# A change to a kernel

A Trainium2 kernel in raw Bass. Each change is traced through the code before it is run; then its result is given, and at the end why.

## The inputs

From the reference program:

~~~python
D_MODEL = 1024
BATCH = 1
SEQ = 256
DEPTH = 2
HEAD_DIM = 64
N_MIX_HEADS = D_MODEL // HEAD_DIM
A_Q_HEADS = N_MIX_HEADS // 2
A_KV_HEADS = 2
B_Q_HEADS = N_MIX_HEADS - A_Q_HEADS
B_KV_HEADS = 2
MIX_WIDTH = (A_Q_HEADS + B_Q_HEADS) * HEAD_DIM
QA_W = A_Q_HEADS * HEAD_DIM
KVA_W = A_KV_HEADS * HEAD_DIM
QB_W = B_Q_HEADS * HEAD_DIM
KVB_W = B_KV_HEADS * HEAD_DIM
IN_WIDTH = QA_W + 2 * KVA_W + QB_W + 2 * KVB_W
SPLITS = [QA_W, QA_W + KVA_W, QA_W + 2 * KVA_W, QA_W + 2 * KVA_W + QB_W,
          QA_W + 2 * KVA_W + QB_W + KVB_W]
BLOCK = 128
WINDOW = 128
GRID_W = 64
ROPE_THETA = 10000.0
ROPE_FREQS = HEAD_DIM // 4
PEER_HEADS = 8
PEER_NKEYS = 128
PEER_EXPERTS = PEER_NKEYS * PEER_NKEYS
PEER_DKEY = 256
PEER_TOPK = 16
PEER_CHUNK = 128
DEEPNORM_ALPHA = (2.0 * DEPTH) ** 0.25
DEEPNORM_BETA = (8.0 * DEPTH) ** -0.25
LN_EPS = 1e-5
RMS_EPS = 1e-6
NEG_INF = -1e30
DEPTH_2 = 1
MEM_LEN = 256
CONV_WIDTH = D_MODEL // 2
CONV_K = 3
ATT_HEADS = 8
KV_GROUPS = 2
def setup_inputs(seed=0):
    out = dict(first_inputs(seed))
    for name, value in second_inputs(seed + 1).items():
        if name != "x":
            out[name + "_2"] = value
    return out
def setup_inputs(seed=0):
    import zlib
    import numpy as np
    out = dict(_drawn_inputs(seed))
    spreads = {}
    factors = {'qn_g': 8.0,
     'kn_g': 7.188,
     'sink': 8.0,
     'gn_a_g': 3.714,
     'gn_b_g': 5.013,
     'pe_kc_2': 7.963}
    for name, (base, spread) in spreads.items():
        noise = np.random.default_rng([zlib.crc32(name.encode()), seed]).standard_normal(out[name].shape)
        drawn = base * np.exp(spread * noise) if base else spread * noise
        out[name] = __import__('jax').numpy.asarray(drawn.astype(out[name].dtype))
    for name, factor in factors.items():
        out[name] = (out[name] * factor).astype(out[name].dtype)
    return out
~~~

## The kernel

This version passes the check below. Parts that the changes do not touch are left out, as marked.

~~~python
import math
import numpy as np
import concourse.bass as bass
from concourse import mybir
from contextlib import ExitStack
P = 128
D = 1024
S = 256
DEPTH = 2
KB = D // P
TT = S // P
HD = 64
CW = 256
CHUNK = KB * CW
N_IN, N_O, N_WQ = 6, 4, 8
# ... lines 16 to 21 stand in the diff
PH, TOPK = 8, 16
N_CONV, N_PROJ2 = 6, 6
# ... lines 24 to 32 left out
TAIL = 26624
SQ = 0.125
PERM = [0, 4, 1, 5, 2, 6, 3, 7]
def build(nc, A, out):
    F32, U32, I32, F32R = mybir.dt.float32, mybir.dt.uint32, mybir.dt.int32, mybir.dt.float32r
    ALU, ACT, AX = mybir.AluOpType, mybir.ActivationFunctionType, mybir.AxisListType
    MUL, ADD, SUB, MAX = ALU.mult, ALU.add, ALU.subtract, ALU.max
    ctx = ExitStack()
    with ctx:
        def sb(name, shape, dt=F32):
            return ctx.enter_context(nc.sbuf_tensor(name, shape, dt))
        def sem(name):
            return ctx.enter_context(nc.semaphore(name))
        arena = sb("arena", [P, ARENA])
        def region(off, *shape):
            n = int(np.prod(shape))
            assert off + n <= ARENA
            v = arena[:, off:off + n]
            if len(shape) == 2:
                v = v.rearrange("p (a b) -> p a b", a=shape[0])
            if len(shape) == 3:
                v = v.rearrange("p (a b c) -> p a b c", a=shape[0], b=shape[1])
            if len(shape) == 4:
                v = v.rearrange("p (a b c d) -> p a b c d", a=shape[0], b=shape[1], c=shape[2])
            return v
        ring = sb("ring", [P, 2, CHUNK])
        h = sb("h", [P, TT, D])
        wh = sb("wh", [P, 4, QW], F32R)
        wl = sb("wl", [P, 4, QW], F32R)
        xh = sb("xh", [P, KB, S], F32R)
        xl = sb("xl", [P, KB, S], F32R)
# ... lines 64 to 78 left out
        mv = sb("mv", [P, TT, 2])
        ve = sb("ve", [P, 2 * TT * 8])
        rstd = sb("rstd", [P, 2 * TT * 8])
# ... lines 82 to 99 left out
        gsm = sb("gsm", [P, TT * PH])
        ohA = gains0[:, 0, :].rearrange("p (s n k) -> p s n k", s=2, n=4)
# ... lines 102 to 107 stand in the diff
        def ps2(s):
            return PS[:, 2 * s:2 * s + 2, :].rearrange("p a b -> p (a b)")
        acc = PS[:, 4:8, :].rearrange("p (t c) n -> p t (c n)", t=TT)
        chunk_in = [sem(f"chunk_in{s}") for s in (0, 1)]
        high_ready = [sem(f"high_ready{q}") for q in range(4)]
        parts_ready = [sem(f"parts_ready{q}") for q in range(4)]
        parts_free = [sem(f"parts_free{q}") for q in range(4)]
        xh_ready = [sem(f"xh_ready{s}") for s in (0, 1)]
        chunk_free = [sem(f"chunk_free{s}") for s in (0, 1)]
        act_full = [sem(f"act_full{s}") for s in range(4)]
        dve_full = [sem(f"dve_full{s}") for s in range(4)]
        slot_free = [sem(f"slot_free{s}") for s in range(4)]
        src_ready = sem("src_ready")
# ... lines 121 to 123 left out
        var_ready = sem("var_ready")
        rstd_ready = sem("rstd_ready")
# ... lines 126 to 133 left out
        mem_free = sem("mem_free")
# ... lines 135 to 152 left out
        wst_used = [sem(f"wst_used{s}") for s in (0, 1)]
# ... lines 154 to 159 stand in the diff
        kb_ready = sem("kb_ready")
# ... lines 161 to 166 left out
        dve_own, act_own, pool_own = sem("dve_own"), sem("act_own"), sem("pool_own")
        proj = region(0, TT, 1536)
        qkr = region(3072, TT, 640)
        tmp1 = region(28672, TT, D)
        tmp2 = region(30720, TT, D)
# ... lines 172 to 213 left out
        ss = region(16030, S)
# ... lines 215 to 221 stand in the diff
        vx = region(8192, TT, D)
# ... lines 223 to 238 left out
        def _(sp):
            def stream(src, n):
                with sp.Fori(0, n // 2) as i:
                    for s in (0, 1):
# ... lines 243 to 248 stand in the diff
                dst = (gains0, gains1, gains2)[at + block2 * at]
                for i, g in enumerate(rows):
                    sp.dma_start(dst[:, i, 0:g.shape[-1]],
                                 g.partition_broadcast(P)).then_inc(gain_in[2 * at + i], 16)
# ... lines 253 to 269 stand in the diff
                    sp.wait_ge(chunk_free[s], 2)
                    sp.sem_inc(chunk_free[s], -2)
                    sp.dma_start(ring[:, s, :], A["peer_u"][l, c]).then_inc(chunk_in[s], 16)
                def load_v(c, s):
                    sp.wait_ge(chunk_free[s], 2)
                    sp.sem_inc(chunk_free[s], -2)
                    sp.dma_start(ring[:, s, :], A["peer_v"][l, c]).then_inc(chunk_in[s], 16)
# ... lines 277 to 317 left out
            for i, (dst, src) in enumerate((
                    (causal[:, :, :], A["c_causal"]), (cmpbias[:, :, :], A["c_cmpbias"]),
                    (cmpmask[:, :, :], A["c_cmpmask"]), (hmask[:, :], A["c_hmask"]),
                    (peT[:, :, :], A["pe_2"]), (convw[:, :, :], A["conv_2"]),
                    (w2k[:, :, :, :], A["w2_2"]), (invf[:, :], A["c_invf"].partition_broadcast(P)))):
                sp.dma_start(dst, src).then_inc(consts_in[i], 16)
            sp.dma_start(pos_f[:, :].bitcast(I32), A["pos_2"]).then_inc(consts_in[8], 16)
            stream(lambda c: A["w_in_2"][2 + c], N_CONV + N_PROJ2 - 2)
# ... lines 326 to 335 stand in the diff
            stream(lambda c: A["w_gate_up_2"][c], NFB)
            gain(0, A["norm_ffn_post_2"])
            stream(lambda c: A["w_down_2"][c], NFB // 2 - 1)
            sp.wait_ge(chunk_free[0], 2)
            sp.sem_inc(chunk_free[0], -2)
            sp.dma_start(ring[:, 0, :], A["w_down_2"][NFB // 2 - 1]).then_inc(chunk_in[0], 16)
# ... lines 342 to 346 left out
        def _(pool):
            def own(ins):
                ins.then_inc(pool_own, 1)
                pool.wait_ge(pool_own, 1)
                pool.sem_inc(pool_own, -1)
# ... lines 352 to 364 left out
            def power(n, at=0):
                pool.wait_ge(var_ready, 1)
                pool.sem_inc(var_ready, -1)
                pool.tensor_tensor(rstd[:, at:at + n], ve[:, at:at + n], mhalf[:, :].to_broadcast([P, n]),
                                   ALU.pow).then_inc(rstd_ready, 1)
            power(TT)
            def low_parts(n):
                def chunk(s):
                    for q in range(3):
                        pool.wait_ge(high_ready[q], 1)
                        pool.sem_inc(high_ready[q], -1)
                        pool.tensor_tensor(wl[:, q, :], ring[:, s, q * QW:(q + 1) * QW],
                                           wh[:, q, :].bitcast(F32), SUB).then_inc(
                                               parts_ready[q] if q < 2 else pool_own, 1)
                    pool.wait_ge(pool_own, 1)
                    pool.sem_inc(pool_own, -1)
                    pool.sem_inc(parts_ready[2], 1)
                    pool.sem_inc(chunk_free[s], 1)
                with pool.Fori(0, n // 2):
                    for s in (0, 1):
# ... lines 385 to 392 stand in the diff
                pool.wait_ge(rope_in, 16)
                pool.sem_inc(rope_in, -16)
                for t in range(TT):
                    x = proj[:, t, 0:640].rearrange("p (h d) -> p h d", d=HD)
# ... lines 397 to 402 left out
                    rope(pool, own, x, qkr[:, t, :].rearrange("p (h d) -> p h d", d=HD),
                         ropeA[:, 0, t, :], ropeA[:, 1, t, :], 2, 16,
                         tmp2[:, 0, 0:640].rearrange("p (h d) -> p h d", d=HD),
# ... lines 406 to 412 stand in the diff
                low_parts(N_WQ)
                pool.sem_inc(pool_lows_done, 1)
                with pool.Fori(0, N_ROUTE // 2):
                    for s in (0, 1):
                        for q in (0, 2):
                            pool.wait_ge(high_ready[q], 1)
                            pool.sem_inc(high_ready[q], -1)
                            pool.tensor_tensor(wl[:, q, :], ring[:, s, q * QW:(q + 1) * QW],
                                               wh[:, q, :].bitcast(F32), SUB).then_inc(
# ... lines 422 to 424 left out
                        pool.sem_inc(parts_ready[2], 1)
                        pool.sem_inc(chunk_free[s], 1)
                pool.sem_inc(pool_lows_done, 1)
# ... lines 428 to 444 stand in the diff
            low_parts(NFB)
            low_parts(NFB // 2)
            power(TT)
        @block.tensor
        def _(pe):
# ... lines 450 to 452 left out
            def transposes(s, full, pairs):
                pe.wait_ge(slot_free[s], 1)
                pe.sem_inc(slot_free[s], -1)
                for dst, src in pairs:
                    n = src.shape[0]
                    last = pe.transpose(dst, src, ident[0:n, 0:n])
                last.then_inc(full[s], 1)
            def to_xT(src):
                for t in range(TT):
                    pe.wait_ge(src_ready, 1)
                    pe.sem_inc(src_ready, -1)
                    transposes(t, act_full, [(ps2(t)[:, k * P:(k + 1) * P], src[:, t, k * P:(k + 1) * P])
                                             for k in range(KB)])
                evacuated()
            def rows_by_chunk(s, full, width=CW):
# ... lines 468 to 481 left out
            def chunk_by_cols(s, full):
                pe.wait_ge(slot_free[s], 1)
                pe.sem_inc(slot_free[s], -1)
                for q in range(4):
# ... lines 486 to 493 left out
                    if q < 3:
                        last.then_inc(parts_free[q], 1)
                last.then_inc(full[s], 1)
            def loop2(n, f, *a):
                with pe.Fori(0, n // 2):
                    for s in (0, 1):
                        f(s, *a)
            def weigh(begin=False, end=False):
                for j in range(2):
                    pe.wait_ge(wst_ready[j], 1)
                    pe.sem_inc(wst_ready[j], -1)
                    for c in range(2):
                        q = 2 * j + c
                        pe.wait_ge(parts_ready[q], 1)
                        pe.sem_inc(parts_ready[q], -1)
                        for t in range(TT):
                            for i, (x, w) in enumerate(((0, wh), (0, wl), (1, wh))):
                                last = pe.matmul(acc[:, t, c * 512:(c + 1) * 512],
                                                 wst[x][:, j, t * P:(t + 1) * P], w[:, q, :],
                                                 start=begin and j + i == 0, stop=end and j == 1 and i == 2)
# ... lines 514 to 520 stand in the diff
                    pe.sem_inc(slot_free[s], -1)
                    for r in range(4):
                        prods = score(u, r)
                        for i, (a, b) in enumerate(prods):
                            last = pe.matmul(ps2(s)[:, r * S:(r + 1) * S], a, b, start=i == 0,
                                             stop=i == len(prods) - 1)
                    last.then_inc(dve_full[s], 1)
                def turned(u):
                    pe.wait_ge(probs_ready, 1)
                    pe.sem_inc(probs_ready, -1)
                    transposes(2, act_full, [(ps2(2)[:, i * P:(i + 1) * P],
                                              prb[:, u % 2, i // 2, (i % 2) * P:(i % 2 + 1) * P])
# ... lines 533 to 538 stand in the diff
                    if second:
# ... lines 540 to 549 stand in the diff
                        for o, v in value(u, r):
                            for st in range(TT):
                                last = pe.matmul(o, prT[:, u % 2, 2 * r + st, :], v(st), start=st == 0,
                                                 stop=st == TT - 1)
                    last.then_inc(dve_full[3], 1)
                    if second:
                        evacuated()
# ... lines 557 to 563 stand in the diff
                    for t in range(TT):
                        transposes(t, act_full, [(ps2(t)[:, j * P:(j + 1) * P], src[:, t, j * P:(j + 1) * P])
                                                 for j in range(5)])
                def turn_global():
# ... lines 568 to 570 left out
                pe.wait_ge(src_ready, 1)
                pe.sem_inc(src_ready, -1)
# ... lines 573 to 576 left out
                def score(u, r):
                    ab, g, t = 1 - u // 4, u // 2 % 2, u % 2
                    rows = slice(HD * g, HD * g + HD)
                    return [(qkT[rows, ab, r, t * P:(t + 1) * P], qkT[rows, ab, 4, :])]
# ... lines 581 to 587 stand in the diff
                pe.wait_ge(keys_in, 16)
                def key_scores(c, s):
# ... lines 590 to 596 left out
                    last.then_inc(act_full[1], 1)
# ... lines 598 to 732 left out
            pe.wait_ge(src_ready, 1)
            pe.sem_inc(src_ready, -1)
# ... lines 735 to 739 left out
            def score2(u, r):
                w, g, t = u // 4, u // 2 % 2, u % 2
                rows = slice(HD * g, HD * g + HD)
# ... lines 743 to 747 left out
            for t in range(TT):
                pe.wait_ge(src_ready, 1)
                pe.sem_inc(src_ready, -1)
                transposes(t, act_full, [(ps2(t)[:, k * P:(k + 1) * P], o_all[:, t, k * P:(k + 1) * P])
                                         for k in range(4)])
            evacuated()
# ... lines 754 to 763 stand in the diff
                pe.wait_ge(slot_free[t], 1)
                return [(PS[:, 2 * t, r:r + 1], lambda st: ones[:, 0:1]),
                        (ps2(3)[:, r * S:(r + 1) * S], lambda st: vx[:, st, r * S:(r + 1) * S])]
            attention(TT, score3, value3)
# ... lines 768 to 777 left out
        def _(act):
            def high(s, q):
                if q == 0:
                    act.wait_ge(chunk_in[s], 16)
                    act.sem_inc(chunk_in[s], -16)
                act.wait_ge(parts_free[q], 1)
                act.sem_inc(parts_free[q], -1)
                act.activation(wh[:, q, :], ring[:, s, q * QW:(q + 1) * QW], ACT.Copy).then_inc(high_ready[q], 1)
            def high_parts(n, between=None, result=None, peel=0, late=None):
                for q in range(4):
                    high(0, q)
                if between:
                    between()
                def chunk(c, s, later=True):
                    for q in range(3):
                        high(s, q)
                    if result:
                        result(c - 1, 1 - s)
                    high(s, 3)
                    if late and later:
                        late(c - 2, s)
                if peel:
                    chunk(1, 1, False)
                    chunk(2, 0)
                if n > 2:
                    with act.Fori(peel, (n - 1) // 2) as i:
                        chunk(2 * i + 1, 1)
                        chunk(2 * i + 2, 0)
                if n % 2 == 0:
                    chunk(n - 1, 1)
                if result:
                    result(n - 1, (n - 1) % 2)
                if late:
                    late(n - 2, n % 2)
                    late(n - 1, 1 - n % 2)
            def evac(s, dst, src, parts=None):
                act.wait_ge(act_full[s], 1)
                act.sem_inc(act_full[s], -1)
# ... lines 816 to 831 stand in the diff
                    raw = scale(u)
                    for r in range(4):
                        src = shf[:, u % 2, r, :] if raw is None else ps2(u % 2)[:, r * S:(r + 1) * S]
                        last = act.activation(prb[:, u % 2, r, :], src, ACT.Exp, scale=raw or 1.0,
                                              bias=mxn[:, u % 2, r:r + 1])
                    if raw is None:
                        last.then_inc(probs_ready, 1)
                    else:
                        last.then_inc(act_own, 1)
                        act.wait_ge(act_own, 1)
                        act.sem_inc(act_own, -1)
                        act.sem_inc(probs_ready, 1)
                        act.sem_inc(slot_free[u % 2], 1)
                    if sink(u):
                        act.wait_ge(sinkarg_ready, 1)
# ... lines 847 to 852 stand in the diff
                        exps(u + 1)
                    evac(2, prT[:, u % 2, :, :], ps2(2).rearrange("p (a b) -> p a b", a=8))
                    if half:
# ... lines 856 to 874 stand in the diff
                    act.sem_inc(act_full[1], -1)
                    act.wait_ge(scores_used, 1)
                    act.sem_inc(scores_used, -1)
                    act.activation(scc[s][:, :, :], PS[:, 2, :].rearrange("p (a n) -> p a n", a=4),
                                   ACT.Copy).then_inc(act_own, 1)
                    act.wait_ge(act_own, 1)
                    act.sem_inc(act_own, -1)
# ... lines 882 to 884 left out
                def expert(c, s, j, first=False, kept=False):
                    act.wait_ge(act_full[j], 1)
                    act.sem_inc(act_full[j], -1)
                    act.sem_inc(parts_free[2 * j + 1], 1)
# ... lines 889 to 986 left out
            for kv in range(2):
                act.wait_ge(act_full[kv], 1)
                act.sem_inc(act_full[kv], -1)
                act.sem_inc(chunk_free[1], 2)
# ... lines 991 to 997 left out
            act.wait_ge(act_full[0], 1)
            act.sem_inc(act_full[0], -1)
            act.activation(kcT[0:HD, 0:NCMP], PS[0:HD, 0, 0:NCMP], ACT.Copy)
            act.activation(kcT[HD:P, NCMP:2 * NCMP], PS[HD:P, 0, 0:NCMP], ACT.Copy).then_inc(slot_free[0], 1)
# ... lines 1002 to 1004 left out
            evac(0, prT_c[0:120, :, :], PS[0:120, 0, 0:2 * P].rearrange("p (t n) -> p t n", t=TT))
            act.wait_ge(var2_ready, 1)
            act.sem_inc(var2_ready, -1)
            act.activation(ss[:, :], ss[:, :], ACT.Sqrt).then_inc(std2_ready, 1)
# ... lines 1009 to 1016 stand in the diff
                act.wait_ge(act_full[s], 1)
                act.sem_inc(act_full[s], -1)
                act.sem_inc(parts_free[3], 1)
# ... lines 1020 to 1025 left out
        def _(dve):
            def own(ins):
                ins.then_inc(dve_own, 1)
                dve.wait_ge(dve_own, 1)
                dve.sem_inc(dve_own, -1)
            def bc(ap, *shape):
                return ap.to_broadcast([P, *shape])
            def power(n, scale, eps, sums):
                dve.tensor_scalar(ve[:, 0:n], sums, scale, eps, MUL, ADD).then_inc(var_ready, 1)
                dve.wait_ge(rstd_ready, 1)
                dve.sem_inc(rstd_ready, -1)
# ... lines 1037 to 1059 left out
            def rms_norm(src, dst, at, width=D, ready=True):
                for t in range(TT):
                    dve.tensor_tensor_reduce(out=tmp2[:, t, 0:width], in0=src[:, t, 0:width], in1=src[:, t, 0:width],
                                             scale=1.0, scalar=0.0, op0=MUL, op1=ADD, accum_out=mv[:, t, 0:1])
# ... lines 1064 to 1067 left out
                for t in range(TT):
                    part = dve.scalar_tensor_tensor(dst[:, t, 0:width], src[:, t, 0:width], rstd[:, t:t + 1],
# ... lines 1070 to 1077 left out
            def take_rows(s):
                dve.wait_ge(dve_full[s], 1)
                dve.sem_inc(dve_full[s], -1)
                dve.sem_inc(parts_free[3], 1)
            def low(s, q, freed=1):
                dve.wait_ge(high_ready[q], 1)
                dve.sem_inc(high_ready[q], -1)
                part = dve.tensor_tensor(wl[:, q, :], ring[:, s, q * QW:(q + 1) * QW],
                                         wh[:, q, :].bitcast(F32), SUB)
                if q < 3:
                    part.then_inc(parts_ready[q], 1)
                else:
                    own(part)
                    dve.sem_inc(parts_ready[3], 1)
                    dve.sem_inc(chunk_free[s], freed)
            def low_parts(n):
                with dve.Fori(0, n // 2):
                    for s in (0, 1):
# ... lines 1096 to 1110 stand in the diff
                    dve.sem_inc(dve_full[s], -1)
# ... lines 1112 to 1117 stand in the diff
                    dve.wait_ge(dve_full[3], 1)
                    dve.sem_inc(dve_full[3], -1)
                    finish(u, 3)
            def shift(u, s, scale, biased=None, sink=None):
                b = u % 2
                sc = ps2(s).rearrange("p (r n) -> p r n", r=4)
                if biased is None:
                    own(dve.tensor_reduce(mx[:, b, :], sc, AX.X, MAX))
                    dve.tensor_scalar(mxn[:, b, :], mx[:, b, :], -scale, None, MUL).then_inc(shifted_ready, 1)
# ... lines 1127 to 1133 left out
                if sink is not None:
                    dve.tensor_tensor(snk[:, u % 4, :], sink, mx[:, b, :], SUB).then_inc(sinkarg_ready, 1)
# ... lines 1136 to 1145 left out
            layer_norm(h, h, 0)
# ... lines 1147 to 1162 stand in the diff
                own(dve.tensor_copy(qsc[:, 2 * HD:2 * HD + 8], sinks[:, l, :]))
                qk = proj[:, :, 0:640]
# ... lines 1165 to 1168 left out
                dve.tensor_scalar(ve2[:, :], ve[:, 0:20], 1.0 / HD, 1e-6, MUL, ADD).then_inc(var_ready, 1)
                for ab in range(2):
                    at = 640 if ab == 0 else 1408
                    dve.tensor_copy(vaug[:, :, 2 * ab:2 * ab + 2, 0:HD],
# ... lines 1173 to 1178 stand in the diff
                    ab, g, t = 1 - u // 4, u // 2 % 2, u % 2
                    if ab == 0:
                        shift(u, s, SQ)
                    else:
                        shift(u, s, SQ, biasB[:, t, 4 * g:4 * g + 4, :], qsc[:, 2 * HD + 4 * g:2 * HD + 4 * g + 4])
                def finish(u, s):
# ... lines 1185 to 1203 left out
                    if u % 4 == 3:
                        own(dve.engine_nop())
                        c = slice(16 * (1 - ab), 16 * (1 - ab) + 16)
                        dve.tensor_scalar(ve[:, c], ve[:, c], 1.0 / HD, 1e-6, MUL, ADD).then_inc(var_ready, 1)
                    if u == 5 or u == 7:
                        dve.wait_ge(rstd_ready, 1)
                        dve.sem_inc(rstd_ready, -1)
                        ab = 1 if u == 5 else 0
                        for t in range(TT):
                            x = o_all[:, t, 512 * ab:512 * ab + 512].rearrange("p (h d) -> p h d", d=HD)
                            k = 16 * (1 - ab) + 8 * t
                            part = dve.tensor_tensor(x, x, bc(rstd[:, k:k + 8].unsqueeze(2), 8, HD), MUL)
                            if ab == 0:
# ... lines 1217 to 1223 stand in the diff
                    for s in (0, 1):
                        low(s, 3)
                        take_rows(s)
                        c = bass.ds(512 * i + 256 * s, 256)
                        dve.scalar_tensor_tensor(h[:, :, c], h[:, :, c], ALPHA,
                                                 PS[:, 2 * s:2 * s + 2, 0:CW], MUL,
                                                 ADD).then_inc(slot_free[s], 1)
# ... lines 1231 to 1481 left out
            def blocks(kv):
                for g in range(2):
                    rows = slice(HD * g, HD * g + HD)
# ... lines 1485 to 1593 left out
            dve.sem_inc(mem_free, 1)
            def finish2(u, s):
# ... lines 1596 to 1599 left out
                x = tmp1[:, u % 2, 0:256].rearrange("p (r d) -> p r d", r=4)
                own(dve.tensor_tensor(x, v[:, :, 0:HD], bc(den[:, u % 2, :].unsqueeze(2), 4, HD), MUL))
# ... lines 1602 to 1622 stand in the diff
            def rows_to(dst):
                with dve.Fori(0, 2) as i:
                    for s in (0, 1):
                        low(s, 3)
                        take_rows(s)
                        dve.tensor_copy(dst[:, :, bass.ds(512 * i + 256 * s, 256)],
                                        PS[:, 2 * s:2 * s + 2, 0:CW]
                                        ).then_inc(slot_free[s], 1)
                own(dve.engine_nop())
            rows_to(o_all)
# ... lines 1633 to 1642 stand in the diff
                                  ps2(s).rearrange("p (r d) -> p r d", r=4),
                                  bc(den[:, t, :].unsqueeze(2), 4, S), MUL).then_inc(slot_free[s], 1)
            attention(TT, lambda t, s: shift(t, s, 1.0 / 16), finish3)
            own(dve.engine_nop())
            dve.sem_inc(src_ready, 2)
# ... lines 1648 to 1712 left out
def layout(x):
    a = dict(shape_constants())
    heads = lambda at: [at + HD * i + j for i in PERM for j in range(HD)]
    cols = heads(0) + list(range(512, 768)) + heads(768) + list(range(1280, 1536))
# ... lines 1717 to 1733 left out
    cols = list(range(1536)) + heads(1536) + list(range(2048, w.shape[1]))
# ... lines 1735 to 1760 left out
~~~

## The check

Each version is built for the chip and then run in the instruction-level simulator with its race detector on. The run must end, and the outputs must be finite and agree with the reference within bounds. A version can fail by a data race, a semaphore race, a deadlock, NaN or inf, wrong values, a read of memory that it has not written, or a refusal by the build. The simulator fills memory that was never written with NaN and refuses most reads of bytes that still belong to an earlier tile.

## Change 1, to the kernel above

~~~diff
--- before.py
+++ after.py
@@ -16,6 +16,7 @@
 NK = 128
 QW = CHUNK // 4
 NPAIR = NK // 2
+N_KV = 4
 N_ROUTE = 36
 N_BACK = 14
 N_GATE = N_ROUTE + 2
@@ -102,6 +103,7 @@
         ohB = gains0[:, 1, :].rearrange("p (s n k) -> p s n k", s=2, n=4)
         stg = sb("stg", [P, 2, 2 * S])
         acts = nc.dram_tensor("acts", (DEPTH, NPAIR, P, 2 * S), F32, kind="Internal").ap()
+        kvs = nc.dram_tensor("kvs", (DEPTH, N_KV, P, 2 * S), F32, kind="Internal").ap()
         wst = [m[:, 0:2, :] for m in (xh, xl)]
         back = [gains0[:, b // 2, b % 2 * 512:b % 2 * 512 + 512] for b in range(4)]
         PS = ctx.enter_context(nc.psum_tensor("PS", [P, 8, 512], F32))
@@ -154,6 +156,10 @@
         acc_ready = sem("acc_ready")
         smarg_ready, smexp_ready = sem("smarg_ready"), sem("smexp_ready")
         mem_in = sem("mem_in")
+        mem_used = sem("mem_used")
+        kv_begun = sem("kv_begun")
+        kv_full, kv_free = sem("kv_full"), sem("kv_free")
+        kv_out, kv_saved, kv_in = sem("kv_out"), sem("kv_saved"), sem("kv_in")
         memgain_in = sem("memgain_in")
         ang_ready, trig_ready = sem("ang_ready"), sem("trig_ready")
         gate_arg, gate_exp = sem("gate_arg"), sem("gate_exp")
@@ -215,7 +221,8 @@
         posv = region(16290, 3)
         krow = region(9008, 2 * HD)
         kblk = region(24640, 2, CMPJ, 2 * NCMP)
-        memr = region(0, TT, D)
+        memr = region(TAIL, TT, D)
+        kvo = region(25664, 2 * S)
         gainm = region(24640, 1, D)[:, 0, :]
         qxT = region(4096, KB, S)
         kxT = region(6144, KB, S)
@@ -243,6 +250,10 @@
                         sp.wait_ge(chunk_free[s], 2)
                         sp.sem_inc(chunk_free[s], -2)
                         sp.dma_start(ring[:, s, :], src(2 * i + s)).then_inc(chunk_in[s], 16)
+            def load(src, s):
+                sp.wait_ge(chunk_free[s], 2)
+                sp.sem_inc(chunk_free[s], -2)
+                sp.dma_start(ring[:, s, :], src).then_inc(chunk_in[s], 16)
             def gain(at, *rows, block2=False):
                 sp.wait_ge(gain_free[at], 1)
                 sp.sem_inc(gain_free[at], -1)
@@ -253,17 +264,36 @@
             for s in (0, 1):
                 sp.sem_inc(chunk_free[s], 2)
             gain(0, A["ln_in_g"], A["ln_in_b"])
-            with sp.Fori(0, DEPTH) as l:
-                stream(lambda c: A["w_in"][l, c], N_IN)
+            for l in range(DEPTH):
+                for s in (0, 1):
+                    load(A["w_in"][l, s], s)
                 sp.wait_ge(arena_free, 1)
                 sp.sem_inc(arena_free, -1)
+                sp.dma_start(memr[:, :, :], A["mem_2"][0].rearrange("(t p) d -> p t d", p=P)).then_inc(mem_in, 16)
+                sp.dma_start(gainm[:, :], A["norm_mem_2"].partition_broadcast(P)).then_inc(memgain_in, 16)
+                stream(lambda c: A["w_in"][l, 2 + c], N_IN - 2)
                 sp.dma_start(ropeA[:, :, :, :], A["c_ropeA"]).then_inc(rope_in, 16)
                 gain(1, A["gn_g"][l])
                 sp.dma_start(biasB[:, :, :, :], A["c_biasB"]).then_inc(bias_in, 16)
+                def save_kv(c):
+                    sp.wait_ge(kv_out, 1)
+                    sp.sem_inc(kv_out, -1)
+                    sp.dma_start(kvs[l, c], kvo).then_inc(kv_saved, 16)
+                for c in range(2):
+                    load(A["w_kv_x_2"][N_KV * l + c], c)
                 sp.wait_ge(keys_free, 1)
                 sp.sem_inc(keys_free, -1)
+                sp.wait_ge(mem_used, 1)
+                sp.sem_inc(mem_used, -1)
                 sp.dma_start(peer_k[:, :, :], A["peer_keys"][l]).then_inc(keys_in, 16)
-                stream(lambda c: A["w_o"][l, c], N_O)
+                for c in range(2):
+                    load(A["w_kv_x_2"][N_KV * l + 2 + c], c)
+                for c in range(2):
+                    save_kv(c)
+                    load(A["w_o"][l, c], c)
+                for c in range(2):
+                    save_kv(2 + c)
+                stream(lambda c: A["w_o"][l, 2 + c], N_O - 2)
                 gain(1, A["ln1_g"][l], A["ln1_b"][l])
                 stream(lambda c: A["peer_wq"][l, c], N_WQ)
                 def load_u(c, s):
@@ -326,10 +356,16 @@
             gain(0, A["norm_attn_out_2"])
             stream(lambda c: A["w1_2"][c], 8)
             gain(1, A["norm_mix_post_2"], block2=True)
+            sp.wait_ge(mem_free, 1)
+            sp.sem_inc(mem_free, -1)
+            for c in range(N_KV):
+                sp.dma_start(kxT[:, 2 * c:2 * c + 2, :], kvs[0, c].rearrange("p (b n) -> p b n", b=2)
+                             ).then_inc(kv_in, 16)
+                sp.dma_start(vx[:, :, CW * c:CW * (c + 1)], kvs[1, c].rearrange("p (t n) -> p t n", t=TT)
+                             ).then_inc(kv_in, 16)
             stream(lambda c: A["w_out_2"][c], 4)
             gain(0, A["norm_x_pre_2"])
             stream(lambda c: A["w_q_x_2"][c], 4)
-            stream(lambda c: A["w_kv_x_2"][c], 8)
             gain(0, A["norm_x_post_2"])
             stream(lambda c: A["w_o_x_2"][c], 4)
             gain(1, A["norm_ffn_pre_2"], block2=True)
@@ -385,8 +421,10 @@
                         chunk(s)
                 if n % 2:
                     chunk(0)
-            with pool.Fori(0, DEPTH):
-                low_parts(N_IN)
+            for l in range(DEPTH):
+                low_parts(N_IN - 2)
+                power(TT)
+                low_parts(2)
                 pool.wait_ge(var_ready, 1)
                 pool.sem_inc(var_ready, -1)
                 own(pool.tensor_tensor(rstd2[:, :], ve2[:, :], mhalf[:, :].to_broadcast([P, 20]), ALU.pow))
@@ -406,7 +444,24 @@
                          tmp2[:, 1, 0:640].rearrange("p (h d) -> p h d", d=HD))
                     own(pool.engine_nop())
                 pool.sem_inc(rotated_ready, 1)
+                def kv_lows(s):
+                    for q in range(4):
+                        pool.wait_ge(high_ready[q], 1)
+                        pool.sem_inc(high_ready[q], -1)
+                        part = pool.tensor_tensor(wl[:, q, :], ring[:, s, q * QW:(q + 1) * QW],
+                                                  wh[:, q, :].bitcast(F32), SUB)
+                        if q < 3:
+                            part.then_inc(parts_ready[q], 1)
+                        else:
+                            own(part)
+                            pool.sem_inc(parts_ready[3], 1)
+                            pool.sem_inc(chunk_free[s], 2)
+                pool.wait_ge(kv_begun, 1)
+                pool.sem_inc(kv_begun, -1)
+                kv_lows(1)
+                kv_lows(0)
                 power(16)
+                kv_lows(1)
                 power(16, 16)
                 low_parts(N_O)
                 power(TT)
@@ -428,17 +483,11 @@
                 power(TT)
             power(TT)
             low_parts(N_CONV + N_PROJ2)
-            pool.wait_ge(mem_free, 1)
-            pool.sem_inc(mem_free, -1)
-            pool.dma_start(memr[:, :, :], A["mem_2"][0].rearrange("(t p) d -> p t d", p=P)).then_inc(mem_in, 16)
-            pool.dma_start(gainm[:, :], A["norm_mem_2"].partition_broadcast(P)).then_inc(memgain_in, 16)
-            power(TT)
             power(TT)
             low_parts(4)
             power(TT)
             power(TT)
             low_parts(4)
-            low_parts(8)
             low_parts(4)
             power(TT)
             power(TT)
@@ -514,7 +563,7 @@
                         if c == 0:
                             last.then_inc(parts_free[q], 1)
                     last.then_inc(wst_used[j], 1)
-            def attention(units, score, value, turn=None):
+            def attention(units, score, value, turn=None, before=None, beside=None):
                 def scores(u):
                     s = u % 2
                     pe.wait_ge(slot_free[s], 1)
@@ -533,6 +582,8 @@
                                              for i in range(8)])
                 scores(0)
                 scores(1)
+                if before:
+                    before()
                 turned(0)
                 for u in range(units):
                     second = turn and u + 2 == units // 2
@@ -540,10 +591,14 @@
                         turn()
                     elif u + 2 < units:
                         scores(u + 2)
+                    if beside:
+                        beside(2 * u)
                     if u + 1 < units:
                         turned(u + 1)
                     else:
                         pe.wait_ge(slot_free[2], 1)
+                    if beside:
+                        beside(2 * u + 1)
                     pe.wait_ge(slot_free[3], 1)
                     pe.sem_inc(slot_free[3], -1)
                     for r in range(4):
@@ -557,7 +612,7 @@
                         scores(u + 2)
             pe.wait_ge(consts_pe, 1)
             pe.sem_inc(consts_pe, -1)
-            with pe.Fori(0, DEPTH):
+            for l in range(DEPTH):
                 to_xT(h)
                 loop2(N_IN, rows_by_chunk, dve_full)
                 def turn_qk(src):
@@ -581,7 +636,32 @@
                 def value(u, r):
                     at = 2 * (1 - u // 4) + u // 2 % 2
                     return [(ps2(3)[:, r * 65:(r + 1) * 65], lambda st: vaug[:, st, at, :])]
-                attention(8, score, value, turn_global)
+                def turn_mem():
+                    for t in range(TT):
+                        pe.wait_ge(src_ready, 1)
+                        pe.sem_inc(src_ready, -1)
+                        transposes(2 + t, act_full, [(ps2(2 + t)[:, k * P:(k + 1) * P], memr[:, t, k * P:(k + 1) * P])
+                                                     for k in range(KB)])
+                def kv_quarter(i):
+                    q = i % 4
+                    if i == 0:
+                        pe.wait_ge(slot_free[3], 1)
+                    if q == 0:
+                        pe.wait_ge(kv_free, 1)
+                        pe.sem_inc(kv_free, -1)
+                    pe.wait_ge(parts_ready[q], 1)
+                    pe.sem_inc(parts_ready[q], -1)
+                    for b in range(2):
+                        for k in range(2):
+                            for j, (w, x) in enumerate(((wh, xh), (wh, xl), (wl, xh))):
+                                cols = w[:, q, k * CW:(k + 1) * CW]
+                                rows = x[:, 2 * q + k, :]
+                                if l == 0:
+                                    cols, rows = rows, cols
+                                last = pe.matmul(PS[:, 7, b * S:(b + 1) * S], rows[:, b * P:(b + 1) * P], cols,
+                                                 start=q + b + k + j == 0, stop=q + b + k + j == 7)
+                    last.then_inc(parts_free[q] if q < 3 else kv_full, 1)
+                attention(8, score, value, turn_global, turn_mem, kv_quarter)
                 to_xT(o_all)
                 loop2(N_O, rows_by_chunk, dve_full)
                 to_xT(h)
@@ -754,10 +834,9 @@
             loop2(4, rows_by_chunk, dve_full)
             to_xT(tmp1)
             loop2(4, chunk_by_cols, act_full)
-            to_xT(memr)
-            loop2(4, chunk_by_cols, act_full)
-            loop2(4, rows_by_chunk, act_full)
             evacuated()
+            pe.wait_ge(kv_in, 16 * 2 * N_KV)
+            pe.sem_inc(kv_in, -16 * 2 * N_KV)
             def score3(t, r):
                 return [(qxT[:, 2 * r + b, t * P:(t + 1) * P], kxT[:, 2 * r + b, :]) for b in range(2)]
             def value3(t, r):
@@ -816,16 +895,16 @@
                 if parts is not None:
                     act.sem_inc(parts_free[3], 1)
                 act.activation(dst, src, ACT.Copy).then_inc(slot_free[s], 1)
-            def to_xT(nk=KB, k0=0):
+            def to_xT(nk=KB, k0=0, s0=0):
                 for t in range(TT):
-                    act.wait_ge(act_full[t], 1)
-                    act.sem_inc(act_full[t], -1)
+                    act.wait_ge(act_full[s0 + t], 1)
+                    act.sem_inc(act_full[s0 + t], -1)
                     act.activation(xh[:, k0:k0 + nk, t * P:(t + 1) * P],
-                                   ps2(t)[:, 0:nk * P].rearrange("p (k n) -> p k n", k=nk),
+                                   ps2(s0 + t)[:, 0:nk * P].rearrange("p (k n) -> p k n", k=nk),
                                    ACT.Copy).then_inc(xh_ready[t], 1)
             def halves(s):
                 return PS[:, 2 * s:2 * s + 2, 0:CW]
-            def attention(units, scale, sink=lambda u: False, turned=None):
+            def attention(units, scale, sink=lambda u: False, turned=None, before=None, beside=None):
                 def exps(u):
                     act.wait_ge(shifted_ready, 1)
                     act.sem_inc(shifted_ready, -1)
@@ -847,6 +926,8 @@
                         act.sem_inc(sinkarg_ready, -1)
                         act.activation(esk[:, u % 4, :], snk[:, u % 4, :], ACT.Exp).then_inc(sinkexp_ready, 1)
                 exps(0)
+                if before:
+                    before()
                 for u in range(units):
                     half = turned and u + 1 == units // 2
                     if u + 1 < units and not half:
@@ -856,19 +937,46 @@
                         exps(u + 1)
                     if turned and u + 2 == units // 2:
                         turned()
+                    if beside and u:
+                        beside(u - 1)
+                if beside:
+                    beside(units - 1)
             act.dma_start(h[:, :, :], A["x"][0].rearrange("(t p) d -> p t d", p=P)).then_inc(x_in, 16)
             act.dma_start(qkg[:, :, :], A["qk_g"].partition_broadcast(P)).then_inc(consts_in[20], 16)
             act.dma_start(sinks[:, :, :], A["sink"].partition_broadcast(P)).then_inc(consts_in[21], 16)
             for q in range(4):
                 act.sem_inc(parts_free[q], 1)
-            with act.Fori(0, DEPTH):
+            act.sem_inc(kv_free, 1)
+            for l in range(DEPTH):
                 high_parts(N_IN, to_xT)
                 def qk_out(ab):
                     for t in range(TT):
                         evac(t, qkT[:, ab, 0:5, t * P:(t + 1) * P],
                              ps2(t)[:, 0:640].rearrange("p (k n) -> p k n", k=5))
+                def mem_out():
+                    to_xT(s0=2)
+                    act.sem_inc(mem_used, 1)
+                def kv_high(u):
+                    c = u // 2
+                    if u % 2:
+                        act.wait_ge(kv_full, 1)
+                        act.sem_inc(kv_full, -1)
+                        act.sem_inc(parts_free[3], 1)
+                        if l or c:
+                            act.wait_ge(kv_saved, 16)
+                            act.sem_inc(kv_saved, -16)
+                        act.activation(kvo, PS[:, 7, :], ACT.Copy).then_inc(act_own, 1)
+                        act.wait_ge(act_own, 1)
+                        act.sem_inc(act_own, -1)
+                        act.sem_inc(kv_free, 1)
+                        act.sem_inc(kv_out, 1)
+                    if c + 1 < N_KV:
+                        for q in (2 * (u % 2), 2 * (u % 2) + 1):
+                            high((c + 1) % 2, q)
                 qk_out(1)
-                attention(8, lambda u: None if u < 4 else SQ, lambda u: u < 4, lambda: qk_out(0))
+                for q in range(4):
+                    high(0, q)
+                attention(8, lambda u: None if u < 4 else SQ, lambda u: u < 4, lambda: qk_out(0), mem_out, kv_high)
                 high_parts(N_O, to_xT)
                 def scores_out(c, s):
                     act.wait_ge(act_full[1], 1)
@@ -1009,8 +1117,6 @@
             attention(8, lambda u: None)
             high_parts(4, lambda: to_xT(nk=4, k0=4))
             high_parts(4, to_xT, lambda c, s: evac(s, qxT[:, bass.ds(2 * c, 2), :], halves(s), s))
-            high_parts(4, to_xT, lambda c, s: evac(s, kxT[:, bass.ds(2 * c, 2), :], halves(s), s))
-            high_parts(4, None, lambda c, s: evac(s, vx[:, :, bass.ds(CW * c, CW)], halves(s), s))
             attention(TT, lambda u: 1.0 / 16)
             high_parts(4, to_xT)
             def silu(c, s):
@@ -1096,15 +1202,15 @@
                         low(s, 3)
                 if n % 2:
                     low(0, 3)
-            def low_xT(nk=KB, k0=0):
+            def low_xT(nk=KB, k0=0, s0=0):
                 for t in range(TT):
                     dve.wait_ge(xh_ready[t], 1)
                     dve.sem_inc(xh_ready[t], -1)
                     dve.tensor_tensor(xl[:, k0:k0 + nk, t * P:(t + 1) * P],
-                                      ps2(t)[:, 0:nk * P].rearrange("p (k n) -> p k n", k=nk),
+                                      ps2(s0 + t)[:, 0:nk * P].rearrange("p (k n) -> p k n", k=nk),
                                       xh[:, k0:k0 + nk, t * P:(t + 1) * P].bitcast(F32), SUB
-                                      ).then_inc(slot_free[t], 1)
-            def attention(units, first, finish):
+                                      ).then_inc(slot_free[s0 + t], 1)
+            def attention(units, first, finish, before=None):
                 def scores(u):
                     s = u % 2
                     dve.wait_ge(dve_full[s], 1)
@@ -1112,6 +1218,8 @@
                     first(u, s)
                 scores(0)
                 scores(1)
+                if before:
+                    before()
                 for u in range(units):
                     if u + 2 < units:
                         scores(u + 2)
@@ -1147,16 +1255,25 @@
             for i in (20, 21):
                 dve.wait_ge(consts_in[i], 16)
                 dve.sem_inc(consts_in[i], -16)
-            with dve.Fori(0, DEPTH) as l:
+            for l in range(DEPTH):
                 dve.sem_inc(arena_free, 1)
                 low_xT()
-                with dve.Fori(0, N_IN // 2) as i:
+                def take_proj(at, s):
+                    low(s, 3)
+                    take_rows(s)
+                    dve.tensor_copy(proj[:, :, at], PS[:, 2 * s:2 * s + 2, 0:CW]).then_inc(slot_free[s], 1)
+                with dve.Fori(0, N_IN // 2 - 1) as i:
                     for s in (0, 1):
-                        low(s, 3)
-                        take_rows(s)
-                        dve.tensor_copy(proj[:, :, bass.ds(512 * i + 256 * s, 256)],
-                                        PS[:, 2 * s:2 * s + 2, 0:CW]
-                                        ).then_inc(slot_free[s], 1)
+                        take_proj(bass.ds(512 * i + 256 * s, 256), s)
+                dve.wait_ge(mem_in, 16)
+                dve.sem_inc(mem_in, -16)
+                for t in range(TT):
+                    dve.tensor_tensor_reduce(out=tmp2[:, t, :], in0=memr[:, t, :], in1=memr[:, t, :],
+                                             scale=1.0, scalar=0.0, op0=MUL, op1=ADD, accum_out=mv[:, t, 0:1])
+                own(dve.engine_nop())
+                dve.tensor_scalar(ve[:, 0:TT], mv[:, :, 0], 1.0 / D, 1e-6, MUL, ADD).then_inc(var_ready, 1)
+                for s in (0, 1):
+                    take_proj(slice(512 * (N_IN // 2 - 1) + 256 * s, 512 * (N_IN // 2 - 1) + 256 * s + 256), s)
                 own(dve.engine_nop())
                 dve.sem_inc(src_ready, 1)
                 own(dve.tensor_copy(qsc[:, 0:2 * HD], qkg[:, l, :]))
@@ -1173,6 +1290,16 @@
                                     proj[:, :, at:at + 128].rearrange("p t (g d) -> p t g d", g=2))
                 own(dve.memset(vaug[:, :, :, HD:HD + 1], 1.0))
                 dve.sem_inc(vals_ready, 1)
+                dve.wait_ge(rstd_ready, 1)
+                dve.sem_inc(rstd_ready, -1)
+                dve.wait_ge(memgain_in, 16)
+                dve.sem_inc(memgain_in, -16)
+                for t in range(TT):
+                    dve.scalar_tensor_tensor(memr[:, t, :], memr[:, t, :], rstd[:, t:t + 1], gainm,
+                                             MUL, MUL).then_inc(src_ready, 1)
+                for q in range(4):
+                    low(0, q, 2)
+                dve.sem_inc(kv_begun, 1)
                 dve.wait_ge(bias_in, 16)
                 dve.sem_inc(bias_in, -16)
                 def first(u, s):
@@ -1217,7 +1344,7 @@
                                 part.then_inc(src_ready, 1)
                 dve.wait_ge(gain_in[2], 16)
                 dve.sem_inc(gain_in[2], -16)
-                attention(8, first, finish)
+                attention(8, first, finish, lambda: low_xT(s0=2))
                 dve.sem_inc(gain_free[1], 1)
                 low_xT()
                 with dve.Fori(0, N_O // 2) as i:
@@ -1602,21 +1729,6 @@
                 dve.sem_inc(slot_free[s], 1)
                 o = o_all[:, t, 256 * g:256 * g + 256].rearrange("p (r d) -> p r d", r=4)
                 own(dve.tensor_tensor(o, o, x, ADD))
-                if u == 3:
-                    dve.wait_ge(mem_in, 16)
-                    for i in range(TT):
-                        dve.tensor_tensor_reduce(out=tmp2[:, i, :], in0=memr[:, i, :], in1=memr[:, i, :],
-                                                 scale=1.0, scalar=0.0, op0=MUL, op1=ADD, accum_out=mv[:, i, 0:1])
-                    own(dve.engine_nop())
-                    dve.tensor_scalar(ve[:, 0:TT], mv[:, :, 0], 1.0 / D, 1e-6, MUL, ADD).then_inc(var_ready, 1)
-                if u == 5:
-                    dve.wait_ge(rstd_ready, 1)
-                    dve.sem_inc(rstd_ready, -1)
-                    dve.wait_ge(memgain_in, 16)
-                    for i in range(TT):
-                        dve.scalar_tensor_tensor(memr[:, i, :], memr[:, i, :], rstd[:, i:i + 1], gainm,
-                                                 MUL, MUL)
-                    own(dve.engine_nop())
             attention(8, lambda u, s: shift(u, s, SQ, bc(causal[:, u % 2, :].unsqueeze(1), 4, S)), finish2)
             rms_norm(o_all, o_all, 0, 512)
             low_xT(4, 4)
@@ -1633,10 +1745,7 @@
             residual_rms(o_all, 1)
             rms_norm(h, tmp1, 0)
             low_xT()
-            dve.sem_inc(src_ready, 2)
             low_parts(4)
-            low_xT()
-            low_parts(8)
             def finish3(t, s):
                 own(dve.reciprocal(den[:, t, :], PS[:, 2 * t, 0:4]))
                 dve.tensor_tensor(o_all[:, t, :].rearrange("p (r d) -> p r d", r=4),
~~~

### Trace

1. Hunks in order.
- `N_KV = 4`; DRAM `kvs` (2, 4, 128, 512); semaphores `mem_used`, `kv_begun`, `kv_full`, `kv_free`, `kv_out`, `kv_saved`, `kv_in`.
- `memr` moves to TAIL, floats 26624..28672. New `kvo` is 25664..26176. `gainm` is 24640..25664.
- SP: unrolled layer loop, earlier mem loads, four w_kv chunks per layer, `save_kv`, and later eight reads of `kvs` into `kxT` and `vx`. The old w_kv stream goes.
- Pool: an added `power(TT)`, three `kv_lows`; the old mem DMAs, one power and `low_parts(8)` go.
- PE: `before` and `beside`, `turn_mem` on slots 2 and 3, `kv_quarter` in bank 7, a wait of 128 on `kv_in`; three old phases go.
- ACT: `s0`, `mem_out`, `kv_high`; two old `high_parts` go.
- DVE: proj loop split, mem norm moved into each layer, `low(0, q, 2)`, `low_xT(s0=2)`; old mem code goes.

2. Regions: gainm ends at 25664 where kvo begins; kvo ends at 26176, below TAIL; memr ends at 28672 where tmp1 begins. The four are disjoint. The offsets of ropeA, biasB and peer_k are left out.

3. Does the added norm match its power? DVE takes chunks 0..3 (two trips of two), waits `mem_in`, writes `ve[:, 0:TT]` and raises `var_ready`. Pool does `low_parts(4)`, `power(TT)`, then `low_parts(2)`. DVE's next take_proj needs PE, which needs Pool's lows of chunk 4, which follow the power in Pool's strict FIFO. So the later write of `ve` cannot precede the power's read. `rstd_ready` is consumed before memr is scaled, and rstd2 is a separate buffer. Closed.

4. Who supplies mem_in early enough? SP loads w_in 0 and 1, waits `arena_free` (raised at the head of DVE's layer), then issues mem. DVE needs it only after four chunks. No cycle.

5. Weight parts for kv chunk 0: ACT runs `high(0, q)` for q 0..3; DVE runs `low(0, q, 2)`, frees slot 0 by 2, then raises `kv_begun`. Pool starts chunk 1 only after that, so `high_ready` has one waiter at a time. Chunks 1, 2, 3 use slots 1, 0, 1, matching `kv_lows(1)`, `(0)`, `(1)`. DVE's first `low(s, 3)` for w_o comes after finish(7), which needs PE's value(7), which follows quarter 15, which waits for Pool's `parts_ready[3]` of chunk 3. Nothing is stolen.

6. PE quarters: unit 0 runs quarters 0 and 1, unit 3 runs 6 and 7, unit 7 runs 14 and 15, four chunks in all. ACT runs kv_high(0) after evac of unit 1, and kv_high(7) last. kv_high(0) takes q 0, 1 of chunk 1, freed by quarters 0 and 1. kv_high(1) waits `kv_full` (quarter 3), gives `parts_free[3]`, then takes q 2, 3. Quarter 3 sits after `turned(2)`, whose slot 2 ACT freed already and whose evac ACT has passed. No cycle.

7. Could the powers between kv_lows block? `power(16)` waits for DVE finish(3), which needs quarters up to 7, chunk 1 only. finish(5) waits for that power, which needs chunk 2's lows, hence kv_high(3) at ACT unit 4, hence exps(5); DVE's scores(5) ran at unit 3. finish(7) needs chunk 3's lows, hence kv_high(5) at ACT unit 6 after exps(7); scores(7) ran at unit 5, before finish(5). Closed.

8. SP queue: chunks 0, 1, then `keys_free` and `mem_used`, then chunks 2, 3, save 0, w_o 0, save 1, w_o 1, saves 2, 3. w_o 0 needs chunk 2 freed, hence kv_high(3), which waits for save 0, already issued. w_o 1 needs kv_high(5), which waits for save 1, already issued. `mem_used` comes from mem_out, early. The line raising `keys_free` is left out; whether it precedes unit 4 cannot be read.

9. PSUM: turn_mem takes slots 2 and 3 (banks 4..7). `kv_quarter(0)` waits `slot_free[3]`, returned by DVE's second low_xT write, so xl and bank 7 are ready. It does not decrement, and value(0) decrements afterwards, so the count holds. Values use 4*65 = 260 columns of ps2(3), bank 6 only; kv stays in bank 7. ACT reads bank 7 between `kv_full` and `kv_free`. Start holds only at q+b+k+j = 0, which clears bank 7's bits; block b=1 then overwrites its clear columns. Stop is at 3+1+1+2 = 7. Per the Trainium skill's PSUM page that accumulates correctly.

10. Shapes: for l = 0 the swap makes weights stationary (128 outputs) and x moving (256): transposed K. For l = 1 the tokens are stationary: V. Weight index 4*l+c matches the eight old chunks. Reads `kvs[0, c]` to two kxT blocks and `kvs[1, c]` to 256 vx columns agree with b*256 in kvo. wh/wl and xh/xl are all F32R.

11. Block 2 removals: DVE's `src_ready` 2 goes with PE's `to_xT(memr)`; ACT's two high_parts, Pool's 8 lows, SP's 8 chunks and DVE's 8 lows go together. One mem power goes. `kv_in` collects 8 DMAs of 16 = 128, and the wait is for all 128. Balanced.

12. Is kvo reused safely between saves? kv_high(1) of layer 0 has no wait; `if l or c` gives waits for layer 0 c = 1, 2, 3 and layer 1 c = 0..3, seven waits. ACT consumes a save before raising the next `kv_out`, so only one save is in flight and no partial counts mix.

13. There are eight saves but seven waits. Who waits for the eighth, `sp.dma_start(kvs[1, 3], kvo).then_inc(kv_saved, 16)`? All uses of this new semaphore are in the diff. SP later does `sp.wait_ge(mem_free, 1)` and then reads `kvs[1, c]`, c = 3 included. `mem_free` is a DVE increment, and no engine has observed save (1, 3). The other seven are consumed by ACT before later signals that reach SP through `kv_out`; save (0, 3) is consumed at layer 1 c = 0.

14. Does SP's own queue order the write and read? The Trainium skill's "DMA: Bandwidth & Descriptors" says two DMAs through one engine and queue are not ordered for a read of earlier written bytes; the reader must wait for the completion semaphore. Intervening DMAs with their own waits might help on silicon, since the semaphore write is strongly ordered per SDMA engine, but a later transfer may use fewer engines and its completion is no statement about this save. The write of `kvs[1, 3]` and its read have no edge between them.

15. The same missing wait leaves kvo's last read open against later writers of 25664..26176. `kblk` begins at 24640 with size 4*CMPJ*NCMP; those constants are left out, so that overlap stays open. After layer 0 the routing regions are left out too.

16. kxT (6144..8192) and vx (8192..10240) are now filled after `mem_free`, which formerly guarded memr at 0..2048 and gainm. `krow` (9008..9136) lies inside vx. Its users and the block 2 attention regions are left out, so this remains unproven.

17. Weighing: the handshakes, counts and banks hold, so no hang is found on the printed lines. The printed fault is the uncollected eighth `kv_saved`: an unordered DRAM write and read of `kvs[1, 3]`, present on every schedule although the time between them is long. Values would probably be right if the run went on. The forecast is a data race reported at that read, or earlier at a reuse of kvo's bytes. The doubt is whether the detector counts transfers of one issuing queue as ordered.

Verdict before the run: it fails with a data race (chance of passing: 36 in 100).

### Result

The version passed the check. It also gave the right result on a Trainium2 chip.

## Why change 1 passed

A near version failed with a data race:

~~~text
RaceCondition: Single-core race (core 0)
READ(xh) without proper synchronization with prior op WRITE(xh) which is Activation instruction #42, but this READ is only synchronized with Activation instructions through #41.
Prior Instruction I-6560 : ACT Activation out=[dt.float32r@xh_set+128:[[2048, 128], [256, 8], [1, 128]]] in=[dt.float32@PS_set+3072:[[4096, 128], [1, 1024]], 0, 1, 0] func=ActivationFunctionType.Copy  update:S[xh_ready1]++1
[cut]
~~~

From that version to this one:

~~~diff
--- before.py
+++ after.py
@@ -645,4 +645,6 @@
                 def kv_quarter(i):
                     q = i % 4
+                    if i == 0:
+                        pe.wait_ge(slot_free[3], 1)
                     if q == 0:
                         pe.wait_ge(kv_free, 1)
@@ -658,5 +660,5 @@
                                     cols, rows = rows, cols
                                 last = pe.matmul(PS[:, 7, b * S:(b + 1) * S], rows[:, b * P:(b + 1) * P], cols,
-                                                 start=q + k + j == 0, stop=q + k + j == 6)
+                                                 start=q + b + k + j == 0, stop=q + b + k + j == 7)
                     last.then_inc(parts_free[q] if q < 3 else kv_full, 1)
                 attention(8, score, value, turn_global, turn_mem, kv_quarter)
~~~

The tightest new access is PE's first read of `xh` in `kv_quarter(0)`. The memory rows reach `xh` in two halves: `to_xT(s0=2)` on ACT copies `ps2(2)` for t = 0, then `ps2(3)` for t = 1. The t = 0 half is covered because `turned(0)` takes `slot_free[2]`. That count comes back only from `low_xT(s0=2)`, which first waits `xh_ready[0]`. Nothing in `turned(0)` touches slot 3. The line that covers t = 1 is `if i == 0: pe.wait_ge(slot_free[3], 1)`: DVE raises it after waiting `xh_ready[1]`, reading `ps2(3)` and writing `xl`. It therefore orders both `xh` and `xl`, and it frees bank 7, where the quarter writes. There is no decrement, so `value(0)` still finds its count.

The near version lacks that wait. It also starts both blocks, b = 0 and b = 1, with `start`; the second start would clear the bits of block 0 and lose its first partial sum. That is a separate fault, which the message does not report. The message names the write as ACT's copy to `xh_set+128` from `PS_set+3072`. That is token half 1 from slot 3, with `xh_ready1`. The reader was synchronised only through ACT #41, likely the t = 0 copy. The reading instruction is not named; a `kv_quarter(0)` matmul is the likely one, given the lines that differ.

The deciding rule is in the code and the message: a semaphore for the earlier half says nothing of the later one. The passing version was right in the simulator and in one chip run.

The trace in hindsight. The forecast was wrong. Steps 12 and 13 count correctly (eight saves, seven waits on `kv_saved`), but step 14 set the closing argument aside with "a later transfer may use fewer engines" and did not compute k.

The save moves `kvo` to `kvs[l, c]`, 128 rows on both sides, so k = 16. Later loads fill `ring[:, s, :]`, also 128 partitions, likely k = 16 too. The DMA page says each engine's semaphore write lands only after every earlier write from that SDMA engine, across its queues. ACT waits for the full 16 on `chunk_in[s]`, and SP then waits for `chunk_free[s]` before issuing later loads. By the time the `kvs[1, c]` reads are issued, many such round trips have completed, so if k is 16 for those loads the last save has landed. Step 15's open read of `kvo` is then closed in the same way for writers that follow such a round trip: a landed write implies `kvo` was read. Whether the checker reasons so is not shown.

Step 9 was right, but named only `xl` and bank 7, not the `xh` half that the same wait protects.

To carry over. When a matmul is moved beside other work, check that PE waits for every token half of its operand, not only the half whose slot it happens to reuse. Before calling a DMA with no wait of its own a race, compute k for it and for later awaited DMAs of the same queue, since a strongly ordered increment on the same engines of that queue covers earlier writes.
